# A change to a kernel

A Trainium2 kernel in raw Bass. Each change is traced through the code before it is run; then its result is given, and at the end why.

## The inputs

From the reference program:

~~~python
D_MODEL = 1024
BATCH = 1
SEQ = 512
DEPTH = 1
D_MIX = 2 * D_MODEL
D_POOL = D_MIX // 2
D_MLSTM = D_MIX - D_POOL
POOL_WINDOWS = (2, 4, 8, 16)
N_POOL_GROUPS = len(POOL_WINDOWS)
POOL_GROUP_DIM = D_POOL // N_POOL_GROUPS
N_HEADS = 4
HEAD_DIM = D_MLSTM // N_HEADS
QKV_BLOCK = 4
N_QKV_BLOCKS = D_MLSTM // QKV_BLOCK
CONV_WIDTH = 5
CHUNK = 128
N_DIRS = 2
EPS = 1e-6
NEG_INF = -1e30
DEPTH_2 = 2
N_MIXERS = 2
HEAD_DIM_2 = 64
ROPE_THETA = 10000.0
NORM_EPS = 1e-6
NSA_HEADS = 16
NSA_KV_HEADS = 4
CMP_LEN = 32
CMP_STRIDE = 16
CMP_HIDDEN = 256
SLC_LEN = 64
SLC_TOPK = 16
WIN_LEN = 512
FORCE_BONUS = 1e4
SLC_Q_CHUNK = 16
NSA_IN_DIM = NSA_HEADS * HEAD_DIM_2 + 6 * NSA_KV_HEADS * HEAD_DIM_2 + 3 * NSA_HEADS
SWA_HEADS = 16
SWA_KV_HEADS = 2
SWA_WINDOW = 128
SWA_IN_DIM = SWA_HEADS * HEAD_DIM_2 + 2 * SWA_KV_HEADS * HEAD_DIM_2
Q_BLOCK = 128
D_FF = 2816
CONV_WIDTH_2 = 3
N_A = (DEPTH_2 + 1) // 2
N_B = DEPTH_2 // 2
_drawn_inputs = setup_inputs
def setup_inputs(seed=0):
    out = dict(first_inputs(seed))
    for name, value in second_inputs(seed + 1).items():
        if name != "x":
            out[name + "_2"] = value
    return out
def setup_inputs(seed=0):
    import zlib
    import numpy as np
    out = dict(_drawn_inputs(seed))
    spreads = {}
    factors = {'conv_b': 3.187,
     'nsa_cmp_pe_2': 6.799,
     'nsa_gate_b_2': 3.787,
     'swa_b_qkv_2': 2.982,
     'swa_sinks_2': 59.28,
     'swa_b_o_2': 23.921,
     'ffn_conv_b_2': 3.977,
     'norm_mix_2': 6.056,
     'norm_ffn_2': 2.712,
     'norm_final_2': 7.768}
    for name, (base, spread) in spreads.items():
        noise = np.random.default_rng([zlib.crc32(name.encode()), seed]).standard_normal(out[name].shape)
        drawn = base * np.exp(spread * noise) if base else spread * noise
        out[name] = __import__('jax').numpy.asarray(drawn.astype(out[name].dtype))
    for name, factor in factors.items():
        out[name] = (out[name] * factor).astype(out[name].dtype)
    return out
~~~

## The kernel

This version passes the check below. Parts that the changes do not touch are left out, as marked.

~~~python
from contextlib import ExitStack
import numpy as np
import concourse.bass as bass
from concourse import mybir
F32 = mybir.dt.float32
F32R = mybir.dt.float32r
BF16 = mybir.dt.bfloat16
ALU = mybir.AluOpType
ACT = mybir.ActivationFunctionType
AX = mybir.AxisListType
P = 128
S = 512
NT = S // P
D = 1024
KT = D // P
EPS = 1e-6
HEADS = 4
HD = 256
WINDOWS = (2, 4, 8, 16)
TAPS = 5
UPAD = 2
US = S + 2 * UPAD
HQ = 16
DH = 64
NG = 4
CMP = 31
CP = 32
CLEN = 32
FF = 2816
FT = FF // P
FTAPS = 3
RAW = 4
SPL = 2
STAGES = [("in", 32), ("wo_pool", 8), ("wo_m", 8), ("nsa", 21), ("nsa_o", 8), ("gu0", 2 * FT),
# ... lines 35 to 40 left out
NW = _w
RING = {"in": [0, 1, 2, 3, 4, 5, 6], "gu0": [0, 1, 2, 3, 4, 5], "gu1": [0, 1, 2, 3, 4, 5], "swa": [0, 1, 2, 3, 4, 5]}
BANK, HELD, _last = [], [], {}
# ... lines 44 to 49 left out
EDGES = ["wo_m", "nsa_o", "gu0", "swa_o", "gu1"]
LAST_TILE = {"wo_m": KT - 1, "nsa_o": KT - 1, "gu0": 2 * FT - 1, "swa_o": KT - 1, "gu1": 2 * FT - 1}
LEFT = [4, 5, 6, 7, 2, 3, 0, 1]
def x_left(stage, k):
    return (KT - 1) * EDGES.index(stage) + k + 1
def last_in_bank(bank, stage, n):
    return max((T0[stage] + j for j in range(n) if BANK[T0[stage] + j] == bank), default=-1)
XST = [("in", 8), ("wo_pool", 8), ("wo_m", 8), ("nsa", 8), ("gu0", 8), ("down0", FT),
# ... lines 58 to 69 left out
NCOL = _c
NROW = 64
MERGED = {"nsa_o": 3 * KT, "swa_o": NT * KT + 3 * KT}
POOL_TILES = [(2,), (3,), (4, 5), (6, 7)]
NSA_UNITS = [(c, 1 if i >= 2 else 2, m, i) for i in range(NT) for c in range(0, 8, 1 if i >= 2 else 2) for m in range(2)]
SWA_UNITS = [(c, 2, 0, i) for i in range(NT) for c in range(0, 8, 2)]
def key_tiles(i, swa):
    return range(max(i - 1, 0), i + 1) if swa else range(i + 1)
OUT_DVE = 5
OUT_ORDER = [(0, "dve"), (5, "pool"), (1, "dve"), (2, "dve"), (6, "pool"), (3, "dve"), (4, "dve"), (7, "pool")]
class Steps:
    def __init__(self, eng, sem):
        self.eng, self.sem, self.n, self.off = eng, sem, 0, 0
    def mark(self, ins):
        ins.then_inc(self.sem, 1)
        self.n += 1
        return self.n
    def wait(self, n=None):
        self.eng.wait_ge(self.sem, self.off + (self.n if n is None else n))
def build(nc, a):
    with ExitStack() as ctx:
        def sb(name, shape, dt=F32):
            return ctx.enter_context(nc.sbuf_tensor("sb_" + name, shape, dt))
        def sem(name):
            return ctx.enter_context(nc.semaphore(name))
        R = sb("resid", [P, KT, S])
        XH = sb("x_hi", [P, KT, S], F32R)
        XL = sb("x_lo", [P, KT, S], F32R)
        raw = sb("raw", [P, RAW, KT, P])
        WH = sb("w_hi", [P, SPL, KT, P], F32R)
        WL = sb("w_lo", [P, SPL, KT, P], F32R)
        cols = sb("cols", [P, NCOL])
        rows = sb("rows", [P, NROW])
        ident = sb("ident", [P, P])
        ones = sb("ones", [P, P])
        identb = sb("identb", [P, P], BF16)
        masks = sb("masks", [P, 3, P], BF16)
        cmask = sb("cmask", [P, NT, P], BF16)
        rstd = sb("rstd", [P, S])
        small = sb("small", [P, 160])
        PS = ctx.enter_context(nc.psum_tensor("ps", [P, 8, S], F32))
        NA = 30712
        arena = sb("arena", [P, NA])
        def col(name, k=0):
            return cols[:, COLS[name] + k:COLS[name] + k + 1]
        def carve(at, *shape):
            n = int(np.prod(shape))
            v = arena[:, at:at + n]
            if len(shape) == 2:
                v = v.rearrange("p (a b) -> p a b", b=shape[1])
            if len(shape) == 3:
                v = v.rearrange("p (a b c) -> p a b c", b=shape[1], c=shape[2])
            if len(shape) == 4:
                v = v.rearrange("p (a b c d) -> p a b c d", b=shape[1], c=shape[2], d=shape[3])
            return v
# ... lines 125 to 127 left out
        U = carve(o_u, KT, US)
        H = carve(o_u, NT, 1024)
        MZ = carve(o_mz, KT, S)
        px = [carve(o_mz + 544 * i, 544) for i in range(3)]
        C = carve(o_c, KT, S)
# ... lines 133 to 135 left out
        poolw = carve(o_v, 16, P)
        invc = carve(o_v + 2048, 4, S)
        BD = [carve(o_b + 1024 * i, KT, 32, 4) for i in range(3)]
        QK = BD[0]
        BDT = [carve(o_k + KT * P * n, KT, P) for n in range(2)]
        wgm = carve(o_b + 3072, 24, 32)
        PW = [carve(o_b, 1280), carve(o_b + 1280, 1280)]
        WD = carve(o_b + 2560, 2, NT, P)
        WE = carve(o_b + 3584, 2, S)
        NM = carve(o_nm, S)
        ACOL = carve(o_nm + S, 8, DH)
        wqkv = carve(o_b + 4480 - 32, 3, KT, 4)
        bdm = carve(o_b + 4544, 32)
        place_w = carve(o_nm, P)
        wg = carve(o_mz + 2048, 96, 16)
        masks32, cmask32 = carve(o_q, 3, P), carve(o_q + 384, NT, P)
# ... lines 152 to 154 left out
        SQ, RMS = carve(0, 2, S), carve(1024, S)
# ... lines 156 to 158 left out
        QN = carve(o + 2048, KT, S)
        KC, VC = carve(o + 6144, 2, S), carve(o + 7168, 2, S)
        KS, KW = carve(o + 8192, 2, S), carve(o + 9216, 2, S)
        VS, VW = carve(o + 10240, NT, NG, DH), carve(o + 11264, NT, NG, DH)
        o1 = o + 12352
        CW1 = [carve(o1 + 4096 * i, 16, 2 * P) for i in range(2)]
        CO = carve(o1, KT, S)
        TO = [[carve(o1 + 4096 + 512 * u + 256 * m, 2, P) for m in range(2)] for u in range(2)]
        XB = [carve(o1 + 8192 + 2048 * i, 16, NG, CP) for i in range(2)]
        PE_ = carve(o1 + 8192, 2, 2, S)
        PT_ = carve(o1 + 10240, 2, 2, S)
        o2 = o1 + 12288
        WB = carve(o1 + 5120, 2, 2, P)
        CW2 = carve(o2, 2, 2, P)
        HID = [carve(o2 + 512 + 256 * i, 2, NG, CP) for i in range(2)]
        HIDR = carve(o2 + 1024, NG, 2, 2 * CP)
        BDK = carve(o2 + 1536, 2, P)
        BDV = carve(o2 + 1792, 2, 4, DH)
        RS1 = carve(o2 + 2304, S)
        TS, TM = carve(o2 + 3200, S), carve(o2 + 3712, S)
        GT = carve(o2 + 4224, NT, 48)
        SX = [carve(o1 + 8192 + 512 * i, HQ, CP) for i in range(2)]
        PTC = [carve(o1 + 10240 + 512 * i, 4, P) for i in range(2)]
        assert o2 + 4416 <= NA
        MID = carve(o, FT, S)
        AP_ = carve(o + 11264, 2, S + 2)
        CV = carve(o + 12292, 2, S)
        SA = carve(o + 13316, 2, S)
        TU = carve(o + 14340, 2, S)
        SQ6 = [CV[:, 0], CV[:, 1], SA[:, 0], SA[:, 1]]
        TB = KW
# ... lines 190 to 196 left out
        eps, warm = small[:, 120:121], small[:, 121:122]
        mv = sb("mv", [P, 16, 2])
        rv = sb("rv", [P, 16])
        mb = small[:, 92:108]
        dn = sb("dn", [P, 4])
        consts_in = sem("consts_in")
        x_in = [sem(f"x_in{k}") for k in range(KT)]
        cols_in = sem("cols_in")
        raw_in = [sem(f"raw_in{i}") for i in range(RAW)]
        zero_set = sem("zero_set")
        hi_made = sem("hi_made")
        tile_split = sem("tile_split")
        tile_used = sem("tile_used")
        freed = sem("freed")
        xh_ready, xl_ready = sem("xh_ready"), sem("xl_ready")
        x_free = sem("x_free")
        sq_ready, sq_acc, sq_sum, std_ready = sem("sq_ready"), sem("sq_acc"), sem("sq_sum"), sem("std_ready")
        gains_ready, ms_ready = sem("gains_ready"), sem("ms_ready")
        rstd_ready = sem("rstd_ready")
        dve_step = sem("dve_step")
        act_step = sem("act_step")
# ... lines 218 to 248 left out
        ff_conv, ff_silu, mid_ready, down_mm = sem("ff_conv"), sem("ff_silu"), sem("mid_ready"), sem("down_mm")
        out_ready, out_done = sem("out_ready"), sem("out_done")
        block = ctx.enter_context(nc.Block())
        def psum(bank, n=S):
            return PS[:, bank, 0:n]
        def xst(name):
            return X0[name]
        @block.sync
        def _(sp):
            for w in range(NW):
                if w >= RAW:
                    sp.wait_ge(tile_split, w - RAW + 1)
                sp.dma_start(raw[:, w % RAW], a["w"][w]).then_inc(raw_in[w % RAW], 16)
                if w == 0:
                    for k in range(KT):
                        sp.dma_start(R[:, k, :], a["x"][:, k, :]).then_inc(x_in[k], 16)
            for k, ready in OUT_ORDER:
                sp.wait_ge(*((out_d, k + 1) if ready == "dve" else (out_p, k - OUT_DVE + 1)))
                sp.dma_start(a["out"][:, k, :], R[:, k, :]).then_inc(out_done, 16)
            sp.wait_ge(out_done, 16 * KT)
        @block.gpsimd
        def _(pool):
            nc.gpsimd.memset(ones[:], 1.0).then_inc(zero_set, 1)
            nc.gpsimd.memset(eps, EPS).then_inc(zero_set, 1)
            nc.gpsimd.memset(place_w, 0.0).then_inc(zero_set, 1)
            step = Steps(pool, o_step)
            def attention_out(stage, units, v0, swa):
                pool.wait_ge(tile_used, W0[stage])
                if not swa:
                    pool.wait_ge(cs_out, 2 * NT)
                n, groups = (1 if swa else 2), len(units) // (1 if swa else 2)
                for u in range(groups):
                    c, pairs, m, i = units[n * u]
                    t = TO[u % 2][0][:, 0:pairs]
                    at = slice(P * i, P * (i + 1))
                    pool.wait_ge(o_done, v0 + n * u + 1)
                    if not swa:
                        step.mark(nc.gpsimd.tensor_tensor(t, t, CO[:, c:c + pairs, at], ALU.add))
                        pool.wait_ge(o_done, v0 + 2 * u + 2)
                        step.wait()
                        step.mark(nc.gpsimd.tensor_tensor(t, t, TO[u % 2][1][:, 0:pairs], ALU.add))
                        step.wait()
                    for r in range(pairs):
                        step.mark(nc.gpsimd.tensor_copy(XH[:, c + r, at], t[:, r]))
                        step.wait()
                        nc.gpsimd.tensor_tensor(XL[:, c + r, at], t[:, r], XH[:, c + r, at].bitcast(F32), ALU.subtract
                                                ).then_inc(merged, 1)
            for w in range(NW):
                if w == W0["nsa_o"] + 2:
                    attention_out("nsa_o", NSA_UNITS, 0, False)
                if w == W0["swa_o"] + 2:
                    attention_out("swa_o", SWA_UNITS, len(NSA_UNITS), True)
                pool.wait_ge(hi_made, w + 1)
                nc.gpsimd.tensor_tensor(WL[:, w % SPL], raw[:, w % RAW], WH[:, w % SPL].bitcast(F32), ALU.subtract
                                        ).then_inc(tile_split, 1)
                if w == W0["wo_m"] + 1:
                    for j in range(KT):
                        pool.wait_ge(yc_ready, j + 1)
                        pool.wait_ge(mz_ready, j + 1)
                        nc.gpsimd.tensor_tensor(MZ[:, j], C[:, j], MZ[:, j], ALU.mult).then_inc(ym_ready, 1)
            pool.wait_ge(rstd_ready, 7)
            for k in range(OUT_DVE, KT):
                pool.wait_ge(gained, k + 1)
                nc.gpsimd.tensor_tensor(R[:, k], R[:, k], rstd[:], ALU.mult).then_inc(out_p, 1)
        @block.scalar
        def _(act):
            step = Steps(act, act_step)
            act.dma_start(cols[:], a["cols"]).then_inc(cols_in, 16)
            def constants():
                for dst, name in ((wqkv, "wqkv"), (bdm, "bdm"), (poolw, "pool_w"),
                                  (invc, "invc"), (wg, "wg"), (ident[:], "ident"), (rows[:], "rows"),
                                  (masks32, "masks"), (cmask32, "cmask"),
                                  *[(place_w[32 * q:32 * q + 16], "place") for q in range(4)]):
                    act.dma_start(dst, a[name]).then_inc(consts_in, 16)
            def high(w):
                if w >= NW:
                    return
                act.wait_ge(raw_in[w % RAW], 16 * (w // RAW + 1))
                if w >= SPL:
                    act.wait_ge(tile_used, w - SPL + 1)
                nc.scalar.copy(WH[:, w % SPL], raw[:, w % RAW]).then_inc(hi_made, 1)
            def square(q, k, ready=None):
                if ready:
                    act.wait_ge(*ready(k))
                if k == 0 and q:
                    act.wait_ge(rstd_ready, q)
                if k >= 3:
                    act.wait_ge(sq_acc, 7 * q + k - 2)
                nc.scalar.activation(SQ[:, k % 2] if k else RMS, R[:, k], ACT.Square).then_inc(sq_ready, 1)
            def times_gain(ready, gain, behind=None, order=range(KT)):
                for n, k in enumerate(order):
                    if behind and k < KT - 1:
                        act.wait_ge(x_free, x_left(behind, k))
                    act.wait_ge(*ready(n))
                    nc.scalar.mul(XH[:, k], R[:, k], col(gain, k)).then_inc(xh_ready, 1)
            def root(q, bank=7):
                nc.scalar.activation(warm, eps, ACT.Sqrt)
                act.wait_ge(sq_sum, q + 1)
                nc.scalar.activation(RMS, psum(bank), ACT.Sqrt, scale=1.0 / D, bias=eps).then_inc(std_ready, 1)
            act.wait_ge(cols_in, 16)
            high(0)
            times_gain(lambda k: (x_in[k], 16), "g_in")
            high(1)
            for k in range(KT):
                square(0, k)
            act.wait_ge(zero_set, 3)
            constants()
            high(2)
            root(0)
            for j in range(1, 32):
                high(j + 2)
                if j in (13, 15):
                    n = (j - 13) // 2
                    act.wait_ge(qk_mm, n + 1)
                    nc.scalar.copy(QK[:, 4 * n:4 * n + 4].rearrange("p k a b -> p (k a b)"), psum(7)).then_inc(qk_out, 1)
                if 8 <= j < 8 + KT:
                    act.wait_ge(conv_ready, j - 7)
                    nc.scalar.activation(C[:, j - 8], C[:, j - 8], ACT.Silu).then_inc(c_ready, 1)
                if 21 <= j < 21 + KT:
                    act.wait_ge(freed, j - 4)
                    nc.scalar.activation(SZ[:, j - 21], SZ[:, j - 21], ACT.Silu).then_inc(sz_ready, 1)
            for j in range(KT):
                act.wait_ge(freed, 25 + j)
                nc.scalar.activation(MZ[:, j], MZ[:, j], ACT.Silu).then_inc(mz_ready, 1)
            act.wait_ge(tile_used, W0["wo_pool"])
            for k in range(KT):
                act.wait_ge(yp_ready, k + 1)
                nc.scalar.copy(XH[:, k], SZ[:, k]).then_inc(xh_ready, 1)
            act.wait_ge(xl_ready, X0["wo_pool"] + KT)
            for j in range(KT):
                act.wait_ge(k_mm, j + 1)
                nc.scalar.copy(K1[:, j], psum(2 + j % 2)).then_inc(k_out, 1)
            act.wait_ge(gate_mm, 1)
            nc.scalar.activation(G16, psum(7), ACT.Identity, bias=col("b_gates")).then_inc(g16, 1)
# ... lines 383 to 394 left out
            def forward_out(h, i):
                n = NT * h + i
                act.wait_ge(den_ready, n + 1)
                nc.scalar.activation(H[:, i, HD * h:HD * (h + 1)], PS[:, 0, 0:HD], ACT.Copy, scale=dn[:, 2:3]
                                     ).then_inc(fwd_out, 1)
            def times_skip(h):
                act.wait_ge(s_mm1, NT * (h + 1))
                for j in range(2 * h, 2 * h + 2):
                    nc.scalar.mul(C[:, j], C[:, j], col("skip", j)).then_inc(skip_ready, 1)
# ... lines 404 to 434 left out
            nc.scalar.activation(rv[:, 12:16], rv[:, 12:16], ACT.Sqrt).then_inc(hstd, 1)
            act.wait_ge(tile_used, W0["wo_m"])
            for k in range(KT):
                act.wait_ge(ym_ready, k + 1)
                nc.scalar.copy(XH[:, k], MZ[:, k]).then_inc(xh_ready, 1)
            act.wait_ge(xl_ready, X0["wo_m"] + KT)
            for dst, name in ((cs, "cos"), (sn, "sin"), (CW1[0], "cmp_w1k"), (CW1[1], "cmp_w1v"), (CW2, "cmp_w2")):
                act.dma_start(dst, a[name]).then_inc(consts_in, 16)
            act.wait_ge(rstd_ready, 1)
            act.wait_ge(gains_ready, 1)
            def two_squares(k):
                act.wait_ge(freed, T0["wo_m"] + k + 1)
                if k >= 2:
                    act.wait_ge(sq_acc, 7 + 2 * (k - 1))
                nc.scalar.activation(SQ[:, 0] if k else RMS, R[:, k], ACT.Square).then_inc(sq_ready, 1)
                nc.scalar.activation(SQ[:, 1] if k else rstd[:], R[:, k], ACT.Square, scale=col("g_out", k)
                                     ).then_inc(sq_ready, 1)
# ... lines 452 to 463 left out
            act.wait_ge(rstd_ready, 2)
            nc.scalar.activation(RMS, psum(7), ACT.Sqrt, scale=1.0 / D, bias=eps).then_inc(std_ready, 1)
            for j in range(4, 16):
                high(W0["nsa"] + j + 2)
# ... lines 468 to 475 left out
            def c_exp(i):
                act.wait_ge(cs_arg, i + 1)
                nc.scalar.activation(SX[i % 2], SX[i % 2], ACT.Exp).then_inc(cs_exp, 1)
            def c_tout(i):
                act.wait_ge(cs_t, i + 1)
                if i >= 2:
                    act.wait_ge(cs_o, 2 * (i - 1))
                nc.scalar.copy(PTC[i % 2], psum(6).rearrange("p (g t) -> p g t", g=NG)).then_inc(cs_tout, 1)
            def c_out(i):
                for gp in range(2):
                    act.wait_ge(cs_o, 2 * i + gp + 1)
                    nc.scalar.copy(CO[:, 4 * gp:4 * gp + 4, P * i:P * (i + 1)], psum(4 + gp).rearrange("p (c t) -> p c t", t=P)
                                   ).then_inc(cs_out, 1)
            def values_out(n):
                act.wait_ge(tok_t, n + 2)
                g = 2 * (n % 2)
                nc.scalar.copy((VS, VW)[n // 2][:, :, g:g + 2, 0:DH], psum(7).rearrange("p (t g d) -> p t g d", t=NT, d=DH)
                               ).then_inc(tok_out, 1)
# ... lines 494 to 529 left out
                def evac(v):
                    c, pairs, m, i = units[v - v0]
                    n = P * pairs * len(key_tiles(i, swa))
                    act.wait_ge(pt_mm, v + 1)
                    if v >= 2:
                        act.wait_ge(o_mm, v - 1)
                    nc.scalar.copy(PT_[:, v % 2, 1, 0:n], psum(7, n)).then_inc(pt_a, 1)
                def copy_weight(v):
                    c, pairs, m, i = units[v - v0]
                    act.wait_ge(o_mm, v + 1)
                    if v >= 2:
                        act.wait_ge(o_done, v - 1)
                    nc.scalar.copy(WB[:, v % 2, 0:pairs], PS[:, v % 2, 2 * P:2 * P + P * pairs].rearrange("p (r q) -> p r q", q=P)
                                   ).then_inc(w_copied, 1)
# ... lines 544 to 552 left out
            def residual_squares(stage, q):
                done = lambda k: (freed, T0[stage] + k + 1)
                for k in range(KT - 1):
                    high(W0[stage] + k + 2)
                    square(q, k, done)
            def ffn(layer, q):
# ... lines 559 to 563 left out
                def silu(f):
                    act.wait_ge(ff_conv, layer * FT + f + 1)
                    nc.scalar.activation(SA[:, f % 2], CV[:, f % 2], ACT.Silu).then_inc(ff_silu, 1)
# ... lines 567 to 573 left out
                def hidden_high(f):
                    act.wait_ge(mid_ready, layer * FT + f + 1)
                    nc.scalar.copy(XH[:, f % 4], MID[:, f]).then_inc(xh_ready, 1)
                for f in range(4):
                    act.wait_ge(x_free, x_left(f"gu{layer}", f))
                    hidden_high(f)
                for f in range(FT):
                    high(wd + f + 2)
                    if f + 4 < FT:
                        act.wait_ge(tile_used, wd + f + 1)
                        hidden_high(f + 4)
            attention(NSA_UNITS, 0, False)
            residual_squares("nsa_o", 3)
            times_gain(lambda k: (freed, T0["nsa_o"] + k + 1), "g_ffn0", "nsa_o")
            ffn(0, 3)
            act.wait_ge(tile_used, W0["down0"] + FT - 1)
            for dst, name in ((cs, "cos"), (sn, "sin")):
                act.dma_start(dst, a[name]).then_inc(consts_in, 16)
            times_gain(lambda n: (down_added, n + 1), "g_mix1", order=LEFT)
            for k in range(KT):
# ... lines 594 to 596 left out
            def add_bias(j):
                act.wait_ge(freed, T0["swa"] + j + 1)
                b = TB[:, j % 2]
                bias = col("b_k") if j == 0 else col("b_q", j - 1) if j < 9 else col("b_v")
                nc.scalar.activation(b, b, ACT.Identity, bias=bias).then_inc(qb_ready, 1)
# ... lines 602 to 611 left out
            act.wait_ge(tok_t, 6)
            nc.scalar.copy(VS[:, :, 0:2, 0:DH], psum(7).rearrange("p (t g d) -> p t g d", t=NT, d=DH)).then_inc(tok_out, 1)
            attention(SWA_UNITS, len(NSA_UNITS), True)
            residual_squares("swa_o", 5)
# ... lines 616 to 630 left out
        def _(dve):
            step = Steps(dve, dve_step)
            def split_rest(x, gain, order=range(KT), at=0):
                for n, k in enumerate(order):
                    dve.wait_ge(xh_ready, X0[x] + at + n + 1)
                    nc.vector.scalar_tensor_tensor(XL[:, k], R[:, k], col(gain, k), XH[:, k].bitcast(F32),
                                                   ALU.mult, ALU.subtract).then_inc(xl_ready, 1)
            def add_square(q, k):
                dve.wait_ge(sq_ready, 8 * q + k + 1)
                if 7 * q + k > 1:
                    dve.wait_ge(sq_acc, 7 * q + k - 1)
                nc.vector.tensor_tensor(RMS, RMS, SQ[:, k % 2], ALU.add).then_inc(sq_acc, 1)
            def add_two_squares(k):
                for n, total in enumerate((RMS, rstd[:])):
                    dve.wait_ge(sq_ready, 8 + 2 * k + n + 1)
                    dve.wait_ge(sq_acc, 7 + max(2 * (k - 2) + n + 1, 0))
                    nc.vector.tensor_tensor(total, total, SQ[:, n], ALU.add).then_inc(sq_acc, 1)
            def inverse(q, out):
                dve.wait_ge(std_ready, q + 1)
                nc.vector.reciprocal(out, RMS).then_inc(rstd_ready, 1)
                dve.wait_ge(rstd_ready, q + 1)
            def product(stage, j):
                dve.wait_ge(tile_used, W0[stage] + j + 1)
                return BANK[T0[stage] + j]
            def lo(stage, k, src):
                dve.wait_ge(xh_ready, X0[stage] + k + 1)
                nc.vector.tensor_tensor(XL[:, k], src, XH[:, k].bitcast(F32), ALU.subtract).then_inc(xl_ready, 1)
            def add_residual(stage, bias=None, tiles=range(KT), behind=None):
                for k in tiles:
                    b = product(stage, k)
                    if bias:
                        ins = nc.vector.scalar_tensor_tensor(R[:, k], psum(b), col(bias, k), R[:, k], ALU.add, ALU.add)
                    else:
                        ins = nc.vector.tensor_tensor(R[:, k], psum(b), R[:, k], ALU.add)
                    ins.then_inc(freed, 1)
                    if behind and k >= 1:
                        behind(k - 1)
            def norm_tile(k, gain, by):
                nc.vector.scalar_tensor_tensor(R[:, k], R[:, k], col(gain, k), by, ALU.mult, ALU.mult).then_inc(normed, 1)
            dve.wait_ge(cols_in, 16)
            split_rest("in", "g_in")
            for k in range(1, KT):
                add_square(0, k)
            g2 = cols[:, COLS["g_mix0"]:COLS["g_mix0"] + KT]
            nc.vector.tensor_tensor(g2, g2, cols[:, COLS["g_out"]:COLS["g_out"] + KT], ALU.mult).then_inc(gains_ready, 1)
            inverse(0, rstd[:])
            step.mark(nc.vector.memset(U[:, :, 0:UPAD], 0.0))
            step.mark(nc.vector.memset(U[:, :, US - UPAD:US], 0.0))
            step.wait()
            def set_up(j):
                if j == 1:
                    dve.wait_ge(consts_in, 16 * 13)
                if 1 <= j <= 3:
                    nc.vector.tensor_tensor(
                        BD[j - 1], wqkv[:, j - 1].unsqueeze(2).broadcast_to([P, KT, 32, 4]),
                        bdm.unsqueeze(1).unsqueeze(3).broadcast_to([P, KT, 32, 4]), ALU.mult).then_inc(bd_ready, 1)
                if j == 4:
                    dve.wait_ge(bd_ready, 2)
# ... lines 689 to 712 left out
            for j in range(KT):
# ... lines 714 to 728 left out
                step.wait()
                nc.vector.tensor_tensor(pooled[:, j], dst[:, 0:S], x[:, 8:8 + S], ALU.subtract).then_inc(pooled_ready, 1)
            for j in range(KT):
                b = product("in", 16 + j)
# ... lines 733 to 767 left out
            step.wait()
            nc.vector.tensor_tensor(A[0:64], PS[0:64, 6, :], F[0:64], ALU.subtract).then_inc(a_ready, 1)
            dve.wait_ge(a_ready, 1)
            M = t
            step.mark(nc.vector.tensor_tensor_scan(M[0:32], one5[0:32], A[0:32], 0.0, ALU.mult, ALU.max))
            step.mark(nc.vector.tensor_tensor_scan(M[32:64, ::-1], one5[32:64, ::-1], A[32:64, ::-1], 0.0, ALU.mult, ALU.max))
            step.wait()
            nc.vector.tensor_scalar(NM[0:64], M[0:64], -1.0, None, ALU.mult).then_inc(nm_ready, 1)
            nc.vector.tensor_tensor(FM[0:64], F[0:64], M[0:64], ALU.add).then_inc(fm_ready, 1)
            add_residual("wo_pool", tiles=range(2))
# ... lines 778 to 825 left out
            def variance(h0, h1):
                nc.vector.tensor_scalar(rv[:, NT * h0:NT * h1], mv[:, NT * h0:NT * h1, 1], EPS, None, ALU.add
                                        ).then_inc(var_ready, 1)
# ... lines 829 to 843 left out
            def add_skip(j):
                dve.wait_ge(yt_mm, j + 1)
                dve.wait_ge(skip_ready, j + 1)
                nc.vector.scalar_tensor_tensor(C[:, j], psum(2 + j % 6), col("mh", j), C[:, j], ALU.mult, ALU.add
                                               ).then_inc(yc_ready, 1)
# ... lines 849 to 861 left out
            def behind_wo_m(k):
                if k >= 1:
                    add_two_squares(k)
                if k == 1:
                    for kv in range(2):
                        step.mark(nc.vector.memset(XB[kv], 0.0))
                if k == 2:
                    step.mark(nc.vector.memset(BDV, 0.0))
                    step.mark(nc.vector.memset(BDK, 0.0))
# ... lines 871 to 937 left out
            def tokens(j):
                b = product("nsa", 16 + j)
                if j >= 2:
                    dve.wait_ge(tok_t, j - 1)
                nc.vector.tensor_tensor((TS, TM)[j % 2], psum(b), rstd[:], ALU.mult).then_inc(freed, 1)
# ... lines 943 to 1027 left out
                def evac(v):
                    c, pairs, m, i = units[v - v0]
                    n = P * pairs * len(key_tiles(i, swa))
                    dve.wait_ge(pt_mm, v + 1)
                    if v >= 2:
                        dve.wait_ge(o_mm, v - 1)
                    nc.vector.tensor_copy(PT_[:, v % 2, 0, 0:n], psum(6, n)).then_inc(pt_d, 1)
# ... lines 1035 to 1052 left out
                def output(v):
                    c, pairs, m, i = units[v - v0]
                    dve.wait_ge(o_mm, v + 1)
                    u = (v - v0) // (1 if swa else 2)
                    if u >= 2:
                        dve.wait_ge(merged, chunks[u - 2])
                    dve.wait_ge(w_copied, v + 1)
                    nc.vector.tensor_tensor(TO[u % 2][m][:, 0:pairs], PS[:, v % 2, 0:P * pairs].rearrange("p (r q) -> p r q", q=P),
                                            WB[:, v % 2, 0:pairs], ALU.mult).then_inc(o_done, 1)
# ... lines 1062 to 1080 left out
            def ffn(layer):
# ... lines 1082 to 1086 left out
                def rest(f):
                    dve.wait_ge(xh_ready, X0[f"down{layer}"] + f + 1)
                    nc.vector.tensor_tensor(XL[:, f % 4], MID[:, f], XH[:, f % 4].bitcast(F32), ALU.subtract).then_inc(xl_ready, 1)
                def hidden(f):
                    b = f % 2
# ... lines 1092 to 1117 left out
                for n, k in enumerate(LEFT):
                    if n < KT - 1:
                        dve.wait_ge(down_mm, (KT - 1) * layer + n + 1)
                    else:
                        dve.wait_ge(tile_used, W0[f"down{layer}"] + FT)
                    nc.vector.tensor_tensor(R[:, k], psum(k), R[:, k], ALU.add).then_inc(down_added, 1)
            attention(NSA_UNITS, 0, False)
# ... lines 1125 to 1137 left out
            step.mark(nc.vector.tensor_scalar(nsk, rows[:, 48:64], -1.0, None, ALU.mult))
            dve.wait_ge(consts_in, 16 * 20)
            t0 = T0["swa"]
            for j in range(10):
# ... lines 1142 to 1167 left out
        def _(pe):
            mm = nc.tensor.matmul
            def norm(q):
                pe.wait_ge(sq_acc, 7 * (q + 1))
                if q == 0:
                    pe.wait_ge(zero_set, 2)
                mm(psum(7), ones[:], RMS, start=True, stop=True).then_inc(sq_sum, 1)
            def two_norms():
                pe.wait_ge(sq_acc, 7 * 3)
                mm(psum(7), ones[:], RMS, start=True, stop=True).then_inc(sq_sum, 1)
                mm(psum(6), ones[:], rstd[:], start=True, stop=True).then_inc(sq_sum, 1)
            def wait_bank(t):
                if HELD[t] >= 0:
                    pe.wait_ge(freed, HELD[t] + 1)
            def channel_major(stage, j, n):
                w, t = W0[stage] + j, T0[stage] + j
                wait_bank(t)
                pe.wait_ge(tile_split, w + 1)
                s = w % SPL
                order = LEFT if stage == "swa" else range(KT)
                if j == 0 and stage != "in" and stage not in MERGED:
                    for n_, k in enumerate(order):
                        pe.wait_ge(xh_ready, X0[stage] + n_ + 1)
                        mm(psum(BANK[t]), WH[:, s, k], XH[:, k], start=(n_ == 0), stop=False)
                        mm(psum(BANK[t]), WL[:, s, k], XH[:, k], start=False, stop=False)
                    for n_, k in enumerate(order):
                        pe.wait_ge(xl_ready, X0[stage] + n_ + 1)
                        ins = mm(psum(BANK[t]), WH[:, s, k], XL[:, k], start=False, stop=(n_ == KT - 1))
                    ins.then_inc(tile_used, 1)
                    return
                for k in range(KT):
                    if j == 0 and stage in MERGED:
                        pe.wait_ge(merged, MERGED[stage] + k + 1)
                    elif j == 0:
                        pe.wait_ge(xh_ready, X0[stage] + k + 1)
                        pe.wait_ge(xl_ready, X0[stage] + k + 1)
                    out = psum(BANK[t])
                    mm(out, WH[:, s, k], XH[:, k], start=(k == 0), stop=False)
                    mm(out, WH[:, s, k], XL[:, k], start=False, stop=False)
                    ins = mm(out, WL[:, s, k], XH[:, k], start=False, stop=(k == KT - 1))
                    if LAST_TILE.get(stage) == j and k < KT - 1:
                        ins.then_inc(x_free, 1)
                ins.then_inc(tile_used, 1)
            def linear(stage, n=KT, q=None):
                for j in range(n):
                    channel_major(stage, j, n)
                    if j == 1 and q is not None:
                        two_norms() if q == 2 else norm(q)
                    if stage == "in" and j in (12, 14):
                        merge_maps(j // 14)
            def turn_values(n, src, ready, value, bank_free):
                pe.wait_ge(ready, value)
                if bank_free:
                    pe.wait_ge(tok_out, bank_free - 1)
                for i in range(NT):
                    ins = nc.tensor.transpose(PS[:, 7, P * i:P * (i + 1)], src[:, P * i:P * (i + 1)], ident[:])
                ins.then_inc(tok_t, 1)
            def head_scores(h):
                for j in range(NT):
                    if h >= 1:
                        pe.wait_ge(p_ready, 8 * (h - 1) + 2 * j + 2)
                    for e in range(2):
                        ins = mm(psum(2 + j), K1[:, 2 * h + e, P * j:P * (j + 1)], C[:, 2 * h + e], start=(e == 0), stop=(e == 1))
                    ins.then_inc(s_mm1, 1)
            def merge_maps(n):
                pe.wait_ge(bdt_ready, 2)
                if n == 1:
                    pe.wait_ge(qk_out, 1)
                for j in range(4 * n, 4 * n + 4):
                    ins = mm(PS[:, 7, P * (j % 4):P * (j % 4) + P], BDT[1][:, j], BDT[0][:, j], start=True, stop=True)
                ins.then_inc(qk_mm, 1)
# ... lines 1239 to 1270 left out
            pe.wait_ge(g16, 1)
            mm(psum(6), place_w, G16, start=True, stop=True).then_inc(g_placed, 1)
            pe.wait_ge(k_out, KT)
            pe.wait_ge(vt_out, KT)
# ... lines 1275 to 1286 left out
            def maxima_rows(h):
                if h == 0:
                    pe.wait_ge(nm_ready, 1)
                    pe.wait_ge(acol_ready, 1)
                else:
                    pe.wait_ge(w_exp, 8 * h)
                    pe.wait_ge(wd_ready, 2 * h)
                for d in range(2):
                    q = slice(32 * d, 32 * d + 32)
                    mm(psum(6 + d), ident[q, 32 * d + h:32 * d + h + 1].broadcast_to([32, P]), NM[q], start=True, stop=True
                       ).then_inc(m_bc, 1)
            def numerators(h):
                pe.wait_ge(p_ready, 8 * (h + 1))
                for i in range(NT):
                    for d in range(2):
                        n = 8 * h + 2 * i + d
                        if n >= 2:
                            pe.wait_ge((fwd_out, bwd_out)[d], NT * h + i)
                        js = range(i + 1) if d == 0 else range(i, NT)
                        for j in js:
                            at = offs[d][j] + (P * (i - j) if d == 0 else P * i)
                            ins = mm(PS[:, n % 2, 0:257], PW[d][:, at:at + P], V1[:, j, h], start=(j == js[0]), stop=(j == js[-1]))
                        ins.then_inc(num_mm, 1)
# ... lines 1310 to 1364 left out
            def c_turn(i):
                pe.wait_ge(cs_norm, i + 1)
                if i >= 1:
                    pe.wait_ge(cs_tout, i)
                for n in range(4):
                    ins = nc.tensor.transpose(PS[:, 6, P * n:P * (n + 1)],
                                              SX[i % 2][:, 4 * n:4 * n + 4].rearrange("p r c -> p (r c)"), ident[:])
                ins.then_inc(cs_t, 1)
            def c_out(i):
                pe.wait_ge(cs_tout, i + 1)
                for c in range(KT):
                    gp, r = c // 4, c % 4
                    if i >= 1 and r == 0:
                        pe.wait_ge(cs_out, 2 * (i - 1) + gp + 1)
                    ins = mm(PS[:, 4 + gp, P * r:P * (r + 1)], BDV[:, gp, 2 * (c % 2):2 * (c % 2) + 2].rearrange("p r d -> p (r d)"),
                             PTC[i % 2][:, c // 2], start=True, stop=True)
                    if r == 3:
                        ins.then_inc(cs_o, 1)
# ... lines 1383 to 1408 left out
            def attention(units, v0, swa):
                def score(v):
# ... lines 1411 to 1413 left out
                    K = KS[:, 0] if swa else (KS, KW)[m][:, c // 4]
# ... lines 1415 to 1426 left out
                def turn(v):
                    c, pairs, m, i = units[v - v0]
                    pe.wait_ge(p_exp, v + 1)
                    if v >= 1:
                        pe.wait_ge(pt_d, v)
                        pe.wait_ge(pt_a, v)
                    for hh in range(2):
                        for n in range(pairs * len(key_tiles(i, swa))):
                            ins = nc.tensor.transpose(PS[:, 6 + hh, P * n:P * (n + 1)], PE_[:, v % 2, hh, P * n:P * (n + 1)],
                                                      ident[:])
                    ins.then_inc(pt_mm, 1)
                def output(v):
# ... lines 1439 to 1449 left out
                    V = (VS, VW)[m]
# ... lines 1451 to 1466 left out
                    output(v)
            def ffn(layer, q):
                st, sd = f"gu{layer}", f"down{layer}"
                w0, t0, x0 = W0[st], T0[st], X0[st]
                wd, xd = W0[sd], X0[sd]
                linear(st, 2 * FT, q)
                order = sorted(range(KT), key=lambda k: last_in_bank(k, st, 2 * FT))
                for f in range(FT):
                    s, x = (wd + f) % SPL, f % 4
                    pe.wait_ge(tile_split, wd + f + 1)
                    pe.wait_ge(xh_ready, xd + f + 1)
                    pe.wait_ge(xl_ready, xd + f + 1)
                    for n, k in enumerate(order if f == 0 else LEFT if f == FT - 1 else range(KT)):
                        if f == 0 and last_in_bank(k, st, 2 * FT) >= 0:
                            pe.wait_ge(freed, last_in_bank(k, st, 2 * FT) + 1)
                        mm(psum(k), WH[:, s, k], XH[:, x], start=(f == 0), stop=False)
                        mm(psum(k), WH[:, s, k], XL[:, x], start=False, stop=False)
                        ins = mm(psum(k), WL[:, s, k], XH[:, x], start=False, stop=(f == FT - 1))
                        if f == FT - 1 and n < KT - 1:
                            ins.then_inc(down_mm, 1)
                    ins.then_inc(tile_used, 1)
            attention(NSA_UNITS, 0, False)
            pe.wait_ge(o_done, len(NSA_UNITS))
# ... lines 1490 to 1504 left out
            pe.wait_ge(sq_acc, 7 * 6 + 3)
            mm(psum(LEFT[0]), ones[:], RMS, start=False, stop=True).then_inc(sq_sum, 1)
def _tiles(w):
    k, m = w.shape
    return np.ascontiguousarray(w.reshape(KT, P, m // P, P).transpose(2, 1, 0, 3))
def _vec(v):
    return v.reshape(-1, P).T
_QUADS = [np.arange(16 * q, 16 * q + 16) for q in range(2)]
PERM = np.concatenate([np.concatenate([x, x + 32]) for x in _QUADS])
def _constants():
    r, c = np.arange(P)[:, None], np.arange(P)[None, :]
    low = np.float32(-1e30)
    masks = np.stack([np.where(m, np.float32(0), low) for m in (c >= r, c <= r, c > r)], 1)
# ... lines 1518 to 1521 left out
    cmask = np.ascontiguousarray(cm.reshape(NT, P, P).transpose(1, 0, 2))
# ... lines 1523 to 1526 left out
    invc = (1.0 / np.stack(counts)).astype(np.float32)
# ... lines 1528 to 1530 left out
    freq = np.tile(PERM % 32, 2)
    sign = np.tile(np.where(PERM < 32, -1.0, 1.0), 2).astype(np.float32)[:, None]
    place = np.zeros((16, P), np.float32)
# ... lines 1534 to 1543 left out
def _layout(i):
# ... lines 1545 to 1571 left out
    def put(name, v):
        c[:, COLS[name]:COLS[name] + v.shape[1]] = v
# ... lines 1574 to 1584 left out
    put("pe_k", np.tile(pe[0].T[PERM], (2, 1)))
    put("pe_v", np.tile(pe[1].T, (2, 1)))
# ... lines 1587 to 1600 left out
def kernel(**inputs):
    import concourse.bacc as bacc
    from concourse.bass_utils import run_bass_kernel_spmd
    nc = bacc.Bacc("TRN2", target_bir_lowering=False, num_devices=1)
    arrays = {**_constants(), **_layout(inputs)}
    arrays = {f"in_{n}": np.ascontiguousarray(v) for n, v in arrays.items()}
    aps = {n[3:]: nc.dram_tensor(n, v.shape, mybir.dt.from_np(v.dtype), kind="ExternalInput").ap() for n, v in arrays.items()}
    aps["out"] = nc.dram_tensor("out", (P, KT, S), F32, kind="ExternalOutput").ap()
    build(nc, aps)
    r = run_bass_kernel_spmd(nc, [arrays], core_ids=[0])
    got = r.results[0]["out"]
    return np.ascontiguousarray(got.transpose(2, 1, 0).reshape(1, S, D))
~~~

## The check

Each version is built for the chip and then run in the instruction-level simulator with its race detector on. The run must end, and the outputs must be finite and agree with the reference within bounds. A version can fail by a data race, a semaphore race, a deadlock, NaN or inf, wrong values, a read of memory that it has not written, or a refusal by the build. The simulator fills memory that was never written with NaN and refuses most reads of bytes that still belong to an earlier tile.

## Change 1, to the kernel above

~~~diff
--- before.py
+++ after.py
@@ -205,6 +205,7 @@
         raw_in = [sem(f"raw_in{i}") for i in range(RAW)]
         zero_set = sem("zero_set")
         hi_made = sem("hi_made")
+        w0_hi, w0_lo, gain_in = sem("w0_hi"), sem("w0_lo"), sem("gain_in")
         tile_split = sem("tile_split")
         tile_used = sem("tile_used")
         freed = sem("freed")
@@ -255,13 +256,24 @@
             return X0[name]
         @block.sync
         def _(sp):
-            for w in range(NW):
-                if w >= RAW:
-                    sp.wait_ge(tile_split, w - RAW + 1)
+            def constants():
+                for dst, name in ((wqkv, "wqkv"), (bdm, "bdm"), (poolw, "pool_w"),
+                                  (invc, "invc"), (wg, "wg"), (ident[:], "ident"), (rows[:], "rows"),
+                                  (masks32, "masks"), (cmask32, "cmask"),
+                                  *[(place_w[32 * q:32 * q + 16], "place") for q in range(4)]):
+                    sp.dma_start(dst, a[name]).then_inc(consts_in, 16)
+            for k in range(KT):
+                sp.dma_start(R[:, k, :], a["x"][:, k, :]).then_inc(x_in[k], 16)
+            for w in range(1, RAW):
+                sp.dma_start(raw[:, w], a["w"][w]).then_inc(raw_in[w], 16)
+            sp.wait_ge(zero_set, 3)
+            constants()
+            for w in range(RAW, NW):
+                if w == RAW:
+                    sp.wait_ge(w0_lo, 1)
+                else:
+                    sp.wait_ge(tile_split, w - RAW)
                 sp.dma_start(raw[:, w % RAW], a["w"][w]).then_inc(raw_in[w % RAW], 16)
-                if w == 0:
-                    for k in range(KT):
-                        sp.dma_start(R[:, k, :], a["x"][:, k, :]).then_inc(x_in[k], 16)
             for k, ready in OUT_ORDER:
                 sp.wait_ge(*((out_d, k + 1) if ready == "dve" else (out_p, k - OUT_DVE + 1)))
                 sp.dma_start(a["out"][:, k, :], R[:, k, :]).then_inc(out_done, 16)
@@ -293,12 +305,14 @@
                         step.wait()
                         nc.gpsimd.tensor_tensor(XL[:, c + r, at], t[:, r], XH[:, c + r, at].bitcast(F32), ALU.subtract
                                                 ).then_inc(merged, 1)
-            for w in range(NW):
+            for w in range(1, NW):
                 if w == W0["nsa_o"] + 2:
                     attention_out("nsa_o", NSA_UNITS, 0, False)
                 if w == W0["swa_o"] + 2:
                     attention_out("swa_o", SWA_UNITS, len(NSA_UNITS), True)
-                pool.wait_ge(hi_made, w + 1)
+                if w == 1:
+                    pool.wait_ge(xl_ready, KT)
+                pool.wait_ge(hi_made, w)
                 nc.gpsimd.tensor_tensor(WL[:, w % SPL], raw[:, w % RAW], WH[:, w % SPL].bitcast(F32), ALU.subtract
                                         ).then_inc(tile_split, 1)
                 if w == W0["wo_m"] + 1:
@@ -313,13 +327,11 @@
         @block.scalar
         def _(act):
             step = Steps(act, act_step)
-            act.dma_start(cols[:], a["cols"]).then_inc(cols_in, 16)
-            def constants():
-                for dst, name in ((wqkv, "wqkv"), (bdm, "bdm"), (poolw, "pool_w"),
-                                  (invc, "invc"), (wg, "wg"), (ident[:], "ident"), (rows[:], "rows"),
-                                  (masks32, "masks"), (cmask32, "cmask"),
-                                  *[(place_w[32 * q:32 * q + 16], "place") for q in range(4)]):
-                    act.dma_start(dst, a[name]).then_inc(consts_in, 16)
+            act.dma_start(cols[:, 0:KT], a["cols"][:, 0:KT]).then_inc(gain_in, 16)
+            act.dma_start(raw[:, 0], a["w"][0]).then_inc(raw_in[0], 16)
+            act.dma_start(cols[:, KT:], a["cols"][:, KT:]).then_inc(cols_in, 16)
+            act.wait_ge(zero_set, 3)
+            nc.scalar.copy(warm, eps)
             def high(w):
                 if w >= NW:
                     return
@@ -345,14 +357,14 @@
                 nc.scalar.activation(warm, eps, ACT.Sqrt)
                 act.wait_ge(sq_sum, q + 1)
                 nc.scalar.activation(RMS, psum(bank), ACT.Sqrt, scale=1.0 / D, bias=eps).then_inc(std_ready, 1)
+            act.wait_ge(gain_in, 16)
+            times_gain(lambda k: (x_in[k], 16), "g_in")
             act.wait_ge(cols_in, 16)
-            high(0)
-            times_gain(lambda k: (x_in[k], 16), "g_in")
+            square(0, 0)
+            square(0, 1)
             high(1)
-            for k in range(KT):
+            for k in range(2, KT):
                 square(0, k)
-            act.wait_ge(zero_set, 3)
-            constants()
             high(2)
             root(0)
             for j in range(1, 32):
@@ -667,8 +679,13 @@
                         behind(k - 1)
             def norm_tile(k, gain, by):
                 nc.vector.scalar_tensor_tensor(R[:, k], R[:, k], col(gain, k), by, ALU.mult, ALU.mult).then_inc(normed, 1)
+            dve.wait_ge(raw_in[0], 16)
+            nc.vector.tensor_copy(WH[:, 0], raw[:, 0]).then_inc(w0_hi, 1)
+            dve.wait_ge(w0_hi, 1)
+            nc.vector.tensor_tensor(WL[:, 0], raw[:, 0], WH[:, 0].bitcast(F32), ALU.subtract).then_inc(w0_lo, 1)
+            dve.wait_ge(gain_in, 16)
+            split_rest("in", "g_in")
             dve.wait_ge(cols_in, 16)
-            split_rest("in", "g_in")
             for k in range(1, KT):
                 add_square(0, k)
             g2 = cols[:, COLS["g_mix0"]:COLS["g_mix0"] + KT]
@@ -1182,7 +1199,7 @@
             def channel_major(stage, j, n):
                 w, t = W0[stage] + j, T0[stage] + j
                 wait_bank(t)
-                pe.wait_ge(tile_split, w + 1)
+                pe.wait_ge(tile_split, w)
                 s = w % SPL
                 order = LEFT if stage == "swa" else range(KT)
                 if j == 0 and stage != "in" and stage not in MERGED:
@@ -1208,10 +1225,35 @@
                     if LAST_TILE.get(stage) == j and k < KT - 1:
                         ins.then_inc(x_free, 1)
                 ins.then_inc(tile_used, 1)
+            def first_tile():
+                pe.wait_ge(w0_hi, 1)
+                for k in range(KT):
+                    pe.wait_ge(xh_ready, k + 1)
+                    mm(psum(BANK[0]), WH[:, 0, k], XH[:, k], start=(k == 0), stop=False)
+                pe.wait_ge(w0_lo, 1)
+                for k in range(KT):
+                    mm(psum(BANK[0]), WL[:, 0, k], XH[:, k], start=False, stop=False)
+                for k in range(KT):
+                    pe.wait_ge(xl_ready, k + 1)
+                    ins = mm(psum(BANK[0]), WH[:, 0, k], XL[:, k], start=False, stop=(k == KT - 1))
+                ins.then_inc(tile_used, 1)
+            def second_tile():
+                pe.wait_ge(hi_made, 1)
+                for k in range(KT):
+                    mm(psum(BANK[1]), WH[:, 1, k], XH[:, k], start=(k == 0), stop=False)
+                for k in range(KT):
+                    mm(psum(BANK[1]), WH[:, 1, k], XL[:, k], start=False, stop=False)
+                pe.wait_ge(tile_split, 1)
+                for k in range(KT):
+                    ins = mm(psum(BANK[1]), WL[:, 1, k], XH[:, k], start=False, stop=(k == KT - 1))
+                ins.then_inc(tile_used, 1)
             def linear(stage, n=KT, q=None):
                 for j in range(n):
-                    channel_major(stage, j, n)
-                    if j == 1 and q is not None:
+                    if stage == "in" and j < 2:
+                        second_tile() if j else first_tile()
+                    else:
+                        channel_major(stage, j, n)
+                    if j == (3 if stage == "in" else 1) and q is not None:
                         two_norms() if q == 2 else norm(q)
                     if stage == "in" and j in (12, 14):
                         merge_maps(j // 14)
@@ -1473,7 +1515,7 @@
                 order = sorted(range(KT), key=lambda k: last_in_bank(k, st, 2 * FT))
                 for f in range(FT):
                     s, x = (wd + f) % SPL, f % 4
-                    pe.wait_ge(tile_split, wd + f + 1)
+                    pe.wait_ge(tile_split, wd + f)
                     pe.wait_ge(xh_ready, xd + f + 1)
                     pe.wait_ge(xl_ready, xd + f + 1)
                     for n, k in enumerate(order if f == 0 else LEFT if f == FT - 1 else range(KT)):
~~~

### Trace

1. The diff, in order:
 - New semaphores `w0_hi`, `w0_lo`, `gain_in`.
 - SP queue: x tiles first, raw slots 1 to 3, `wait_ge(zero_set, 3)`, the thirteen constants DMAs (`consts_in`), then raw tiles from w = 4 with the `tile_split` count lowered by one and `w0_lo` for w = 4.
 - Pool: the split loop starts at w = 1, with `xl_ready` >= 8 before w = 1 and `hi_made` lowered by one.
 - ACT: `cols` is loaded in two parts around `raw[:, 0]`; `copy(warm, eps)` is added; `high(0)` and `constants()` are gone; `times_gain` comes first, then squares 0 and 1, `high(1)`, squares 2 to 7, `high(2)`, `root(0)`.
 - DVE: makes `WH[:, 0]` and `WL[:, 0]`, then runs `split_rest` after `gain_in`.
 - PE: `channel_major` and `ffn` wait for a `tile_split` lower by one; `first_tile` and `second_tile` take j = 0 and 1 of stage "in"; the norm of stage "in" is issued after j = 3, where it was after j = 1.

2. Raw slots. Tile 0 arrives by `act.dma_start(raw[:, 0], a["w"][0]).then_inc(raw_in[0], 16)`. DVE waits `raw_in[0]` >= 16, copies, waits `w0_hi`, and subtracts with `.then_inc(w0_lo, 1)`. SP refills slot 0 with w = 4 after `sp.wait_ge(w0_lo, 1)`, so both reads of tile 0 are complete. For w = 5 the wait is `tile_split` >= 1. Pool increments for w = 1, 2, 3, ..., so value w means that tile w is split, and 1 frees slot 1. At the last trip, w = NW-1, value NW-1-4 frees the tile four earlier. `high(4)` wants `raw_in[0]` >= 32, and DMA 4 is issued only after the first sixteen were observed, so the two DMAs do not mix on the semaphore. The Trainium skill's DMA page warns of exactly such mixing when two are in flight; here they never are.

3. `hi_made` renumbering. `high(1)` gives 1 and `high(w)` gives w. Pool waits `hi_made` >= w, which matches. `channel_major` for tile w waits `tile_split` >= w, which likewise means that tile w itself is split. In `ffn`, `wd + f` is the tile number, so it agrees too.

4. Is anything read before it is written at the start? ACT's `copy(warm, eps)` follows `wait_ge(zero_set, 3)`, and the memset of `eps` is one of those three. `times_gain` reads `col("g_in", k)` after `gain_in`, which covers columns 0 to 7. That `g_in` lies there is decided in the left-out `COLS` lines and is not guessed at. The squares read `R[:, k]` after ACT has passed `x_in[k]`. The `place` DMAs now sit behind SP's own `zero_set` wait, so the zeroing of `place_w` precedes them. No fault in the printed part.

5. `first_tile`. It waits `w0_hi`, then `xh_ready` k+1 by k, then `w0_lo`, then `xl_ready` k+1. The XH tiles come from `times_gain` on ACT, which needs `gain_in` and `x_in`, behind the `zero_set` wait on the same queue. The XL tiles come from `split_rest` on DVE, which needs `xh_ready` and `gain_in`. All can arrive. `start` is set on k = 0 alone, `stop` on the final matmul, and `tile_used` becomes 1.

6. `second_tile`. It waits `hi_made` >= 1, from `high(1)`. On ACT that follows `square(0, 0)` and `square(0, 1)`, neither of which waits for `sq_acc`. XL needs no new wait, since `first_tile` on the same queue passed `xl_ready` >= 8. Then `tile_split` >= 1 needs Pool's w = 1, which waits `xl_ready` >= 8 and `hi_made` >= 1, both reachable. `tile_used` becomes 2.

7. ACT's next items. Squares 3 to 7 wait `sq_acc` >= k-2; DVE's `add_square` loop delivers these after `split_rest` and `cols_in`. `high(2)` waits `raw_in[2]` and `tile_used` >= 1, given by `first_tile`. `hi_made` becomes 2, Pool splits tile 2 (`tile_split` = 2), and PE's `channel_major("in", 2)` passes `wait_ge(tile_split, 2)`. `tile_used` becomes 3.

8. Can tile 3 arrive before the norm? After `high(2)` ACT runs `root(0)`, which holds `act.wait_ge(sq_sum, q + 1)`, i.e. `sq_sum` >= 1. Only afterwards comes `for j in range(1, 32): high(j + 2)`, whose first trip is `high(3)`. The printed first increment of `sq_sum` is in `norm(0)`, now called under `if j == (3 if stage == "in" else 1) and q is not None`, after the j = 3 call of `channel_major`. That call executes `pe.wait_ge(tile_split, w)` with w = 3. Pool's third increment needs `pool.wait_ge(hi_made, 3)`. `hi_made` stands at 2, from `high(1)` and `high(2)`.

9. The chain thus closes on itself. PE waits at tile 3 for `tile_split` = 3. Pool waits for `hi_made` = 3. ACT waits in `root(0)` for `sq_sum` = 1 before issuing `high(3)`. `norm(0)` stands behind tile 3 on PE. In the earlier version the norm followed j = 1, before any need of tile 3, so `root(0)` could finish.

10. Is there an escape? The call of `linear` for "in" lies in left-out lines. The new expression has an effect only if that call passes q, and `norm` carries its own `if q == 0` branch, so q = 0 is the reading the printed lines support. Without q here, `norm(0)` would have to be issued some other way, and the changed `3` would be dead. DVE offers no way out: `inverse(0, rstd[:])` waits `std_ready` from that same `root(0)`. SP moves no further tile either: with `tile_split` at 2 it can load w = 6 and no more. No other producer of `hi_made` is printed.

11. Other waits that went with removed blocks. `consts_in` counts are unchanged at thirteen DMAs, so `set_up`'s wait of 16 * 13 keeps its meaning, and the later ACT DMAs on that semaphore come long after. ACT's squares still follow `cols_in`, and DVE's product `g2` follows its own `cols_in` wait.

12. Weighing. The renumbering, the slot reuse and the two special tiles are consistent, and no unordered access was found before the third tile. The cycle of step 9 does not depend on timing, since every wait in it is in program order on its engine. The run is expected to stop with PE, Pool, ACT and then DVE waiting for ever, so the forecast is a deadlock.

Verdict before the run: it deadlocks (chance of passing: 4 in 100).

### Result

The version deadlocked.

~~~text
DeadlockException: Deadlock detected!
simulate(): machine quiescent with 56 timeline(s) still parked — deadlock:
  core 0 I-1429: parked on SemWait { wait: SyncWait { sync_type: semaphore, id: 127, ant_name: Some("sq_sum"), wait_mode: sem_ge_imm, wait_value: Some(1), wait_reg: None }, receive_overhead_ns: 8 }
  core 0 I-3658: parked on SemWait { wait: SyncWait { sync_type: semaphore, id: 128, ant_name: Some("std_ready"), wait_mode: sem_ge_imm, wait_value: Some(1), wait_reg: None }, receive_overhead_ns: 7 }
  core 0 I-551: parked on SemWait { wait: SyncWait { sync_type: semaphore, id: 115, ant_name: Some("hi_made"), wait_mode: sem_ge_imm, wait_value: Some(3), wait_reg: None }, receive_overhead_ns: 35 }
[cut]
~~~

## Trying a fix

Steps 8 and 9 found it: I-1429 (`sq_sum` >= 1) is ACT's `root(0)`, I-551 (`hi_made` >= 3) Pool, I-3658 (`std_ready` >= 1) DVE's `inverse`; the rest is cut. `high(3)` must precede `root(0)`, which keeps the norm after j = 3 as intended.

~~~diff
--- before.py
+++ after.py
@@ -367,6 +367,7 @@
                 square(0, k)
             high(2)
+            high(3)
             root(0)
-            for j in range(1, 32):
+            for j in range(2, 32):
                 high(j + 2)
                 if j in (13, 15):
~~~

`high(3)` needs `raw_in[3]` and `tile_used` >= 2, which `second_tile` supplies without the norm. Pool then splits tile 3, PE reaches `norm(0)`, and `root(0)` ends. The dropped trip j = 1 did only `high(3)`, so `hi_made` keeps its numbering. Slot 1 is free by the same `tile_used` wait. The remaining risk is a later fault that the deadlock hid, likely in left-out lines if anywhere. Chance of passing: 87 in 100.

The patched version passed the check.

The patched version passed, so the cycle is gone and no later fault showed; it was not run on a chip. The patch cures the fault and keeps the norm after j = 3. ACT's `root(0)` now also follows `high(3)`, but `norm(0)` needs tile 3 first anyway. "`high(3)` must precede `root(0)`" holds only with that placement: by the printed waits, a norm after j = 2 needs no tile beyond the one that `high(2)` makes, and `high(2)` already precedes `root(0)` (not tried).

## Why change 1 failed

The rule comes from the code: each engine's waits run in program order, so a producer that stands behind a tile cannot supply an engine that waits for it before making that tile. In the original kernel the norm followed j = 1, so tile 3 was not needed first. On a chip. A chip would hang as well; the Trainium skill's hang page lists unsatisfiable semaphore waits as a cause (not run).

The trace in hindsight. The forecast was right, by the true cause. Step 8 decided it, and step 9 closed the cycle. Step 10 read q = 0 into the left-out call of `linear`; the wait parked on `sq_sum` fits it. Step 4 left open whether `g_in` lies in the first eight columns; the patched version, which passes with the same split load, settles that for the simulator.

To carry over. When a producer such as a norm's matmul is moved later on one queue, list the tiles now ahead of it and check that every engine feeding those tiles can do so before it waits, itself or through another engine, for that producer's result.
